# A change to a kernel

A Trainium2 kernel in raw Bass. Each change is traced through the code before it is run; then its result is given, and at the end why.

## The inputs

From the reference program:

~~~python
D_MODEL = 1024
BATCH = 1
SEQ = 256
DEPTH = 2
DEC_BATCH = 8
DEC_SEQ = 1
PAST_LEN = 256
PAGE_SIZE = 128
N_META = 16
N_A_LAYERS = DEPTH // 2
N_B_LAYERS = DEPTH - N_A_LAYERS
A_HEADS = 4
A_DK_TOT = D_MODEL // 2
A_DV_TOT = D_MODEL
A_DK = A_DK_TOT // A_HEADS
A_DV = A_DV_TOT // A_HEADS
A_GATE_RANK = 16
A_GATE_TAU = 16.0
A_CHUNK = 64
A_IN = 2 * A_DK_TOT + 2 * A_DV_TOT + A_GATE_RANK
B_HEADS = 16
B_HD = D_MODEL // B_HEADS
B_QBLOCK = 128
KV_IN = 2 * D_MODEL + B_HEADS
D_FF = ((8 * D_MODEL // 3 + 255) // 256) * 256
EPS = 1e-6
kernel_name = 'gla_fox_yoco_macaron_meta_step'
~~~

The reference program's inputs, by name, type and shape:

~~~text
x_prompt: float32 [1, 256, 1024]
x_sample: float32 [8, 1, 1024]
state_gla: float32 [1, 8, 4, 128, 256]
cache_k: float32 [20, 128, 16, 64]
cache_v: float32 [20, 128, 16, 64]
cache_logf: float32 [20, 128, 16]
page_table: int32 [8, 2]
meta_tokens: float32 [16, 1024]
norm_ffn1: float32 [2, 1024]
ffn1_w_gate: float32 [2, 1024, 2816]
ffn1_w_up: float32 [2, 1024, 2816]
ffn1_w_down: float32 [2, 2816, 1024]
norm_mix: float32 [2, 1024]
norm_ffn2: float32 [2, 1024]
ffn2_w_gate: float32 [2, 1024, 2816]
ffn2_w_up: float32 [2, 1024, 2816]
ffn2_w_down: float32 [2, 2816, 1024]
gla_w_in: float32 [1, 1024, 3088]
gla_w_alpha2: float32 [1, 16, 512]
gla_b_alpha: float32 [1, 512]
gla_g_head: float32 [1, 256]
gla_w_out: float32 [1, 1024, 1024]
kv_norm: float32 [1024]
kv_w_in: float32 [1024, 2064]
kv_b_f: float32 [16]
fox_w_q: float32 [1, 1024, 1024]
fox_w_out: float32 [1, 1024, 1024]
final_norm: float32 [1024]
~~~

## The kernel

This version passes the check below. Parts that the changes do not touch are left out, as marked.

~~~python
import concourse.bass as bass
from concourse import mybir
from contextlib import ExitStack
P = 128
D = 1024
KB = D // P
META, SEQ, SMP = 16, 256, 8
PRM = META + SEQ
TOK = PRM + SMP
FF = 2816
FB = FF // P
UPW = KB * P
DNT = FB // 2
DNW = DNT * P
SLOTS = 4
AH, DV = 4, 256
BH, HD = 16, 64
# ... lines 18 to 24 stand in the diff
for _name in ("ffn0", "gla", "ffn1", "kv", "ffn2", "fox", "ffn3"):
    if _name.startswith("ffn"):
# ... lines 27 to 33 left out
CHUNK0, UNIT0, COUNT, TILES, NEXT = {}, {}, {}, {}, {}
_c = _u = 0
for _i, (_name, _n, _t) in enumerate(SEGS):
# ... lines 37 to 41 left out
GAINS = ("ffn0", "gla", "ffn1", "kv", "ffn2", "fox", "ffn3", "final")
GAIN = {n: i for i, n in enumerate(GAINS)}
# ... lines 44 to 50 stand in the diff
    _at += _w
NCOL = _at
def misc_plan():
    first = [("stat", 0), ("stat", 1), ("a", 0)] + [("z", h) for h in range(AH)]
    gla = [("vt", i, h) for i in range(3) for h in range(2)] + [("vs", 0), ("vs", 1), ("ks", 0)]
# ... lines 56 to 61 left out
    for n in range(SMP):
        if n + 1 < SMP:
            gla += [("kv", n + 1, 0), ("kv", n + 1, 1)]
        if 1 <= n <= AH:
            gla += [("hn", n - 1)]
    gla += [("hns", 0)]
# ... lines 68 to 91 stand in the diff
    f32, f32r = mybir.dt.float32, mybir.dt.float32r
    i32, bf16 = mybir.dt.int32, mybir.dt.bfloat16
    ALU, ACT = mybir.AluOpType, mybir.ActivationFunctionType
    AX = mybir.AxisListType
    PLAN = misc_plan()
    n_phys = cache_k.shape[0]
    ctx = ExitStack()
    with ctx:
        def sb(name, shape, dt=f32, where=ctx):
            return where.enter_context(nc.sbuf_tensor(name, shape, dt))
        def sem(name):
            return ctx.enter_context(nc.semaphore(name))
        raw = [sb(f"raw{s}", [P, DNW]) for s in range(SLOTS)]
        w_hi = [sb(f"w_hi{s}", [P, DNW], f32r) for s in range(SLOTS)]
        w_lo = [sb(f"w_lo{s}", [P, DNW], f32r) for s in range(SLOTS)]
        X = sb("X", [P, KB, TOK])
        XG = sb("XG", [P, KB, TOK])
        XH = sb("XH", [P, KB, TOK], f32r)
        XL = sb("XL", [P, KB, TOK], f32r)
        RS = sb("RS", [P, TOK])
        rs_tmp = sb("rs_tmp", [P, TOK])
        SQ = sb("SQ", [P, 1, TOK])
# ... lines 114 to 122 stand in the diff
        CC = sb("CC", [BH, PRM])
        def part(name):
            return const[:, COL[name][0]:COL[name][1]]
        ident = part("ident")
# ... lines 127 to 132 stand in the diff
            g_s = sb("g_s", [P, 2, TOK], f32, s)
            sil = sb("sil", [P, 2, TOK], f32, s)
# ... lines 135 to 154 left out
        O = XG
# ... lines 156 to 158 left out
        OSQ = QKVR[:, 0:KB, :]
        RH = BB
# ... lines 161 to 173 stand in the diff
            LD = sb("LD", [P, 2 * P + 1], f32, s)
            SD = sb("SD", [P, 2 * P + 1], f32, s)
            PD = sb("PD", [P, 2 * P + 1], f32, s)
# ... lines 177 to 188 stand in the diff
        bank = [ctx.enter_context(nc.psum_tensor(f"bank{i}", [P, 512], f32)) for i in range(4)]
        misc = [ctx.enter_context(nc.psum_tensor(f"misc{i}", [P, 512], f32)) for i in range(3)] + bank
        held = ctx.enter_context(nc.psum_tensor("held", [P, 512], f32))
        raw_in = [sem(f"raw_in{s}") for s in range(SLOTS)]
        x_in, const_in = sem("x_in"), sem("const_in")
        hi_ready, lo_ready = sem("hi_ready"), sem("lo_ready")
        chunk_used = sem("chunk_used")
        bank_free = sem("bank_free")
        x_new = sem("x_new")
        ss_ready, rs_ready, rs_sq = sem("ss_ready"), sem("rs_ready"), sem("rs_sq")
        xg_ready, xh_ready, xl_ready = sem("xg_ready"), sem("xh_ready"), sem("xl_ready")
        g_ready, sil_ready, h_ready = sem("g_ready"), sem("sil_ready"), sem("h_ready")
        hh_ready, hid_ready = sem("hh_ready"), sem("hid_ready")
        misc_full = [sem(f"misc_full{i}") for i in range(7)]
        misc_free = [sem(f"misc_free{i}") for i in range(7)]
        held_full = sem("held_full")
        pool_step, dve_step, act_step = sem("pool_step"), sem("dve_step"), sem("act_step")
        a_ready, z_ready, l_ready = sem("a_ready"), sem("z_ready"), sem("l_ready")
        b_ready, d_ready, e_ready, m_ready, m_used = (sem(n) for n in (
            "b_ready", "d_ready", "e_ready", "m_ready", "m_used"))
        tok_ready, st_ready = sem("tok_ready"), sem("st_ready")
        ke_ready, sp_ready, sp_out = sem("ke_ready"), sem("sp_ready"), sem("sp_out")
        s_in = [sem(f"s_in{i}") for i in range(GSLOTS)]
        s_out = [sem(f"s_out{i}") for i in range(GSLOTS)]
        zero3, hi3, all3 = sem("zero3"), sem("hi3"), sem("all3")
        km_ready, s_ready, s_used = sem("km_ready"), sem("s_ready"), sem("s_used")
        o_ready, osq_ready, sr_ready = sem("o_ready"), sem("osq_ready"), sem("sr_ready")
        of_ready, oh_ready, ol_ready = sem("of_ready"), sem("oh_ready"), sem("ol_ready")
        rh_in, rh_out = sem("rh_in"), sem("rh_out")
        kvout, lf_in, lf_ready, lf_done = sem("kvout"), sem("lf_in"), sem("lf_ready"), sem("lf_done")
        ones_ready, ela_ready, qb_zero, fo_done = sem("ones_ready"), sem("ela_ready"), sem("qb_zero"), sem("fo_done")
# ... lines 220 to 226 stand in the diff
        tab_in, y_ready, y_done = sem("tab_in"), sem("y_ready"), sem("y_done")
        block = ctx.enter_context(nc.Block())
        def full(eng, key):
            b, n = PLAN[key]
            eng.wait_ge(misc_full[b], n + 1)
            return misc[b]
        def freed(ins, key):
            ins.then_inc(misc_free[PLAN[key][0]], 1)
# ... lines 235 to 249 stand in the diff
            use(n - 1, half, 1)
        @block.sync
        def _(sp):
            def load_pages():
                n = SMP * NPG
                sp.wait_ge(tab_in, 16)
                sp.wait_ge(x_new, 2 + KB * 4)
                for i in range(2 * n):
# ... lines 258 to 266 stand in the diff
                    sp.dma_start(PG[i % PAGES][:, :], (cache_k if i < n else cache_v)[page]).then_inc(page_in[i % PAGES], 16)
            sp.dma_start(const[:, :], small).then_inc(const_in, 16)
            sp.dma_start(X[:, :, :], x_all.rearrange("k p t -> p k t")).then_inc(x_in, 16)
            for s in range(SLOTS):
                sp.dma_start(raw[s][:, 0:UPW], up_w[s]).then_inc(raw_in[s], 16)
            for seg, n, tiles in SEGS:
                if tiles == DNT:
                    src, first = down_w, int(seg[3]) * 2 * KB
                elif seg.endswith("_up"):
                    src, first = up_w, int(seg[3]) * 2 * FB
                else:
                    src, first = mix_w, MIX0[seg]
# ... lines 279 to 294 left out
        def _(pool):
            steps = [0]
            def step(ins):
                steps[0] += 1
                ins.then_inc(pool_step, 1)
                pool.wait_ge(pool_step, steps[0])
# ... lines 301 to 343 left out
            pool.wait_ge(bank_free, SLOTS + UNIT0["kv_in"] + 16)
            pool.dma_start(k_out.rearrange("k p t -> p k t"), Kf[:, :, :]).then_inc(kvout, 16)
            pool.dma_start(v_out.rearrange("k p t -> p k t"), Vf[:, :, :]).then_inc(kvout, 16)
# ... lines 347 to 349 left out
            step(nc.gpsimd.memset(QB[:, :, :, :], 0.0))
            step(nc.gpsimd.memset(NM[:, :, :], 0.0))
# ... lines 352 to 357 stand in the diff
                pool.wait_ge(s_out[i], 16 * SMP // GSLOTS)
            pool.wait_ge(sp_out, 16)
            pool.wait_ge(kvout, 32)
            pool.wait_ge(lf_done, 16)
        @block.scalar
        def _(act):
            steps = [0]
            def step(ins):
                steps[0] += 1
                ins.then_inc(act_step, 1)
                act.wait_ge(act_step, steps[0])
            def split(seg, half, par):
                w = TILES[seg] * P
                for k in range(2):
                    s = 2 * par + k
                    c = half * 4 + (CHUNK0[seg] + s)
                    act.wait_ge(raw_in[s], half * 16 + 16 * (CHUNK0[seg] // 4 + 1))
                    act.wait_ge(chunk_used, c + 1)
                    nc.scalar.copy(w_hi[s][:, 0:w], raw[s][:, 0:w]).then_inc(hi_ready, 1)
# ... lines 377 to 431 left out
            for i in range(3):
                rows = P if i < 2 else META
# ... lines 434 to 460 left out
            for i in range(3):
                rows = P if i < 2 else META
# ... lines 463 to 468 left out
            for m in range(KB):
                prep("ffn2", m)
# ... lines 471 to 476 stand in the diff
                for i, (key, rows, src, dst) in enumerate((
                        (("s", h, 0), P, slice(0, P), PP[:, q, 0:P]),
# ... lines 479 to 483 left out
                    ins = nc.scalar.activation(dst, misc[PLAN[key][0]][0:rows, src], ACT.Exp,
                                               bias=NM[0:rows, q, i:i + 1], scale=HD ** -0.5,
# ... lines 486 to 515 stand in the diff
            norm_root(6)
        @block.vector
        def _(dve):
            steps = [0]
            def step(ins):
                steps[0] += 1
                ins.then_inc(dve_step, 1)
                dve.wait_ge(dve_step, steps[0])
            def split(seg, half, par):
                w = TILES[seg] * P
                for k in range(2):
                    s = 2 * par + k
                    c = half * 4 + (CHUNK0[seg] + s)
                    dve.wait_ge(hi_ready, c + 1)
                    nc.vector.tensor_tensor(w_lo[s][:, 0:w], raw[s][:, 0:w],
                                            w_hi[s][:, 0:w].bitcast(f32), ALU.subtract).then_inc(lo_ready, 1)
# ... lines 532 to 564 left out
            def scaled(seg, dst):
                def use(g, half, par):
                    for k in range(2):
                        dve.wait_ge(chunk_used, g * 2 + (SLOTS + CHUNK0[seg] + k + 1))
                        nc.vector.tensor_tensor(block_of(dst, g * 2 + k), bank[2 * par + k][:, 0:TOK], RS[:, :],
                                                ALU.mult).then_inc(bank_free, 1)
                return use
# ... lines 572 to 693 left out
                nc.vector.tensor_scalar(KM[:, n % 2, :], K3[:, :].bitcast(f32), part("sel")[0:96, n:n + 1], None,
                                        ALU.mult).then_inc(km_ready, 1)
# ... lines 696 to 700 left out
            def head_out(h):
                dve.wait_ge(rh_out, h + 1)
                for j in range(2):
                    step(nc.vector.tensor_tensor(O[:, 2 * h + j, 0:PRM], O[:, 2 * h + j, 0:PRM], RH[:, h, 0:PRM], ALU.mult))
                    nc.vector.scalar_tensor_tensor(O[:, 2 * h + j, 0:PRM], O[:, 2 * h + j, 0:PRM], part("ghead")[:, j:j + 1],
                                                   R[:, 2 * h + j, 0:PRM], ALU.mult, ALU.mult)
# ... lines 707 to 737 left out
            for j in range(2):
                own = heads(O[:, :, PRM:TOK])[:, :, j, :]
# ... lines 740 to 754 left out
            dve.wait_ge(rs_ready, 4)
# ... lines 756 to 761 left out
            dve.wait_ge(misc_free[PLAN[("f", 0)][0]], PLAN[("f", 0)][1] + 1)
            nc.vector.tensor_scalar(lt[:, 0, :], lt[:, 2, :], part("bf")[0:BH, :], None, ALU.add).then_inc(lf_in, 1)
            dve.wait_ge(l_ready, 2)
            step(nc.vector.tensor_scalar(lt[:, 0, :], lt[:, 0, :], 0.0, None, ALU.min))
            step(nc.vector.tensor_tensor(LG[:, :], lt[:, 0, :], lt[:, 1, :], ALU.subtract))
            nc.vector.tensor_tensor_scan(CC[:, :], ones[0:BH, :], LG[:, 0:PRM], 0.0, ALU.mult, ALU.add).then_inc(lf_ready, 1)
# ... lines 768 to 777 stand in the diff
                rows = CB[32 * k:32 * k + BH, :]
                step(nc.vector.tensor_copy(rows, C8[:, :]))
                if k < 2:
                    step(nc.vector.tensor_copy(part_f[:, :], rows))
                    step(nc.vector.tensor_tensor(C8[:, :], C8[:, :], part_f[:, :], ALU.subtract))
# ... lines 783 to 788 stand in the diff
            def maxima(h):
# ... lines 790 to 795 left out
                nc.vector.tensor_scalar(NM[:, q, 0:2], MX[:, q, 0:2], -(HD ** -0.5), None, ALU.mult).then_inc(nm_ready, 1)
                b = full(dve, ("s", h, 1))
# ... lines 798 to 811 stand in the diff
                b = full(dve, ("lown", 0))
                freed(nc.vector.tensor_tensor(own_t[:, 0, :], b[:, 0:SMP], part("own"), ALU.mult), ("lown", 0))
# ... lines 814 to 817 left out
            def sampled_scores():
                b = full(dve, ("sct", 0))
                step(nc.vector.tensor_tensor(own_t[:, 1, :], b[:, 2 * P:2 * P + SMP], part("own"), ALU.mult))
                step(nc.vector.reduce_sum(col[:, 2:3], own_t[:, 1, :], AX.X))
                nc.vector.scalar_tensor_tensor(SD[:, 2 * P:2 * P + 1], col[:, 2:3], HD ** -0.5, LD[:, 2 * P:2 * P + 1],
                                               ALU.mult, ALU.add)
                freed(nc.vector.scalar_tensor_tensor(SD[:, 0:2 * P], b[:, 0:2 * P], HD ** -0.5, LD[:, 0:2 * P],
                                                     ALU.mult, ALU.add), ("sct", 0))
                taken(dve, ("sct", 0))
                nc.vector.tensor_reduce(col[:, 0:1], SD[:, :], AX.X, ALU.max, negate=True).then_inc(sd_ready, 1)
            def sampled_probs():
                dve.wait_ge(pd_ready, 1)
                step(nc.vector.reciprocal(col[:, 3:4], col[:, 1:2]))
                step(nc.vector.tensor_scalar(PD[:, :], PD[:, :], col[:, 3:4], None, ALU.mult))
# ... lines 832 to 873 stand in the diff
            dve.wait_ge(rs_ready, 6)
            ffn(3, "final", 6)
            norm_square(6)
            dve.wait_ge(rs_ready, 7)
# ... lines 878 to 881 left out
        def _(pe):
            mm = nc.tensor.matmul
            def empty(key):
                b, n = PLAN[key]
                if n:
                    pe.wait_ge(misc_free[b], n)
                return misc[b]
            def filled(ins, key):
                ins.then_inc(misc_full[PLAN[key][0]], 1)
# ... lines 891 to 906 left out
            def down(n, stage):
                seg = f"ffn{n}_down"
# ... lines 909 to 917 left out
            def stat(n):
# ... lines 919 to 1049 left out
            pe.wait_ge(bank_free, SLOTS + UNIT0["kv_in"] + 16)
            token_major(Vf, ("fvt", "fvs"))
            pe.wait_ge(xl_ready, KB * 5)
            project("ffn2_up", XH, XL)
            down(2, 4)
# ... lines 1055 to 1095 stand in the diff
                    ins = nc.tensor.transpose(b[:, g * P:(g + 1) * P], LFp[:, g, :, :].rearrange("p n h -> p (n h)"), ident)
                filled(ins, ("lf", 0))
                b = empty(("lown", 0))
                filled(mm(b[:, 0:SMP], part("rep")[0:BH, :], LG[:, PRM:TOK], start=True, stop=True), ("lown", 0))
            def sampled_scores():
                pe.wait_ge(sc_ready, 1)
                b = empty(("sct", 0))
                for g in range(NPG):
                    nc.tensor.transpose(b[:, g * P:(g + 1) * P], SC[:, g, :, :].rearrange("p n h -> p (n h)"), ident)
                filled(nc.tensor.transpose(b[:, 2 * P:2 * P + SMP], SO[:, :], ident[0:SMP, 0:SMP]), ("sct", 0))
            def sampled_probs():
                pe.wait_ge(pe_ready, 1)
                b = empty(("pdt", 0))
# ... lines 1109 to 1141 stand in the diff
                nc.tensor.transpose(b[:, P:2 * P], PP[:, q, P:2 * P], ident)
                nc.tensor.transpose(b[:, 2 * P:PRM], PP[0:META, q, 3 * P:4 * P], ident[0:META, 0:META])
                nc.tensor.transpose(b[:, PRM:PRM + P], PP[:, q, 2 * P:3 * P], ident)
# ... lines 1145 to 1170 stand in the diff
            project("ffn3_up", XH, XL)
            down(3, 6)
            stat(6)
def constants():
# ... lines 1175 to 1177 left out
    own = (np.arange(P)[:, None] // BH == np.arange(SMP)[None, :]).astype(np.float32)
    rep = np.zeros((P, P), np.float32)
    rep[:BH] = (np.arange(BH)[:, None] == np.arange(P)[None, :] % BH)
# ... lines 1181 to 1187 stand in the diff
    import concourse.bacc as bacc
    from concourse.bass_utils import run_bass_kernel_spmd
# ... lines 1190 to 1233 left out
    def rows(name):
        return r[name].reshape(D, TOK).T
    y, k, v, lf = rows("y_out"), rows("k_out"), rows("v_out"), r["lf_out"].T
# ... lines 1237 to 1240 left out
~~~

## The check

Each version is built for the chip and then run in the instruction-level simulator with its race detector on. The run must end, and the outputs must be finite and agree with the reference within bounds. A version can fail by a data race, a semaphore race, a deadlock, NaN or inf, wrong values, a read of memory that it has not written, or a refusal by the build. The simulator fills memory that was never written with NaN and refuses most reads of bytes that still belong to an earlier tile.

## Change 1, to the kernel above

~~~diff
--- before.py
+++ after.py
@@ -18,7 +18,8 @@
 RANK = 16
 PAGE, NPG = 128, 2
 GSLOTS = 4
-PAGES = 6
+PAGES = 4
+VALUES = {SMP + 3: [0], SMP + 4: [1], SMP + 5: [2, 3], SMP + 6: [4, 5], SMP + 7: [6, 7]}
 EPS = 1e-6
 LEVELS = [1, 2, 4, 8, 16, 32, 64]
 SEGS = []
@@ -44,7 +45,7 @@
 STAGE = {"ffn0": 0, "gla": 1, "ffn1": 2, "kv": 3, "ffn2": 3, "fox": 4, "ffn3": 5, "final": 6}
 COL = {}
 _at = 0
-for _n, _w in (("ident", P), ("mean_d", P), ("mean_dv", P), ("tri", P), ("own", SMP), ("sel", SMP), ("rep", P), ("pick", BH),
+for _n, _w in (("ident", P), ("mean_d", P), ("mean_dv", P), ("tri", P), ("own", SMP), ("sel", SMP), ("hsel", BH), ("quad", 4), ("rep", P), ("pick", BH),
                ("gain", 8 * KB), ("ghead", 2), ("balpha", AH), ("bf", 1), ("walpha2", 4 * P),
                ("wa", KB * RANK), ("wf", KB * BH)):
     COL[_n] = (_at, _at + _w)
@@ -68,24 +69,38 @@
     middle = [("stat", 2), ("stat", 3), ("f", 0)]
     middle += [("fvt", i, h) for i in range(3) for h in range(2)] + [("fvs", 0), ("fvs", 1)]
     middle += [("stat", 4)]
-    fox = [("s", 0, 0), ("s", 0, 1)]
+    fox = [("qt", 0), ("qt", 1), ("s", 0, 0), ("s", 0, 1)]
     for h in range(BH):
         if h + 1 < BH:
             fox += [("s", h + 1, 0), ("s", h + 1, 1)]
-        if h < BH // 2:
-            fox += [("kt", 2 * h, 0), ("kt", 2 * h, 1), ("pt", h), ("kt", 2 * h + 1, 0), ("kt", 2 * h + 1, 1)]
-        elif h == BH // 2:
-            fox += [("lf", 0), ("lown", 0), ("pt", h), ("sct", 0)]
-        elif h == BH // 2 + 1:
-            fox += [("pt", h), ("pdt", 0)]
-        else:
-            fox += [("pt", h)]
+        if h < SMP:
+            fox += [("qb", h, 0), ("qb", h, 1)]
+        elif h == SMP:
+            fox += [("lf", 0), ("lown", 0)]
+        elif h == SMP + 1:
+            fox += [("sct", 0)]
+        elif h == SMP + 2:
+            fox += [("pdt", 0)]
+        fox += [("pt", h)]
+    fox += [("u", n, k) for n in range(SMP) for k in range(2)]
     last = [("stat", 5), ("stat", 6)]
     count, plan = [0] * 7, {}
-    for part, ring in ((first, 3), (gla, 7), (middle, 3), (fox, 5), (last, 3)):
+    for part, ring in ((first, 3), (gla, 7), (middle, 3)):
         for i, k in enumerate(part):
             plan[k] = (i % ring, count[i % ring])
             count[i % ring] += 1
+    side = 0
+    for k in fox + last:
+        if k[0] == "s":
+            b = k[2]
+        elif k[0] == "pt":
+            b = 2
+        elif k[0] == "stat":
+            b = 0
+        else:
+            b, side = 3 + side % 2, side + 1
+        plan[k] = (b, count[b])
+        count[b] += 1
     return plan
 def build(nc, x_all, up_w, down_w, mix_w, small, level_masks, state_in, cache_k, cache_v, cache_f, table,
           y_out, k_out, v_out, lf_out, state_prompt, state_sample):
@@ -114,9 +129,6 @@
         SS = sb("SS", [P, TOK])
         const = sb("const", [P, NCOL])
         tab = sb("tab", [1, SMP * NPG], i32)
-        KVf = sb("KVf", [P, 2 * KB, TOK])
-        Kf, Vf = KVf[:, 0:KB, :], KVf[:, KB:2 * KB, :]
-        Vtok = sb("Vtok", [P, 3, D])
         Vs = sb("Vs", [SMP, D])
         ones = sb("ones", [P, PRM])
         LG = sb("LG", [BH, TOK])
@@ -127,6 +139,10 @@
         gain = part("gain")
         wa = part("wa").rearrange("p (k r) -> p k r", k=KB)
         wf = part("wf").rearrange("p (k r) -> p k r", k=KB)
+        inner = ctx.enter_context(ExitStack())
+        KVf = sb("KVf", [P, 2 * KB, TOK], f32, inner)
+        Vtok = sb("Vtok", [P, 3, D], f32, inner)
+        Kf, Vf = KVf[:, 0:KB, :], KVf[:, KB:2 * KB, :]
         with ExitStack() as s:
             HH = sb("HH", [P, FB, TOK], f32r, s)
             HL = sb("HL", [P, FB, TOK], f32r, s)
@@ -161,13 +177,14 @@
         with ExitStack() as s:
             Qf = sb("Qf", [P, KB, TOK], f32, s)
             PP = sb("PP", [P, 2, P + 2 * P + PRM], f32, s)
-            PTs = sb("PTs", [P, 2, PRM + 144 + META], f32, s)
+            PTH = sb("PTH", [P, 2, PRM + 144 + META], f32r, s)
+            PTL = sb("PTL", [P, 2, PRM + 144 + META], f32r, s)
+            VH = sb("VH", [P, 3, D], f32r, s)
             NM = sb("NM", [P, 2, 3], f32, s)
             MX = sb("MX", [P, 2, 3], f32, s)
             RW = sb("RW", [P, 2, 3], f32, s)
             QB = sb("QB", [P, KB, SMP, 2], f32, s)
             PG = [sb(f"PG{i}", [P, D], f32, s) for i in range(PAGES)]
-            KT = sb("KT", [P, 2, KB, P], f32, s)
             LFp = sb("LFp", [P, NPG, SMP, BH], f32, s)
             SC = sb("SC", [P, NPG, SMP, BH], f32, s)
             SO = sb("SO", [SMP, P], f32, s)
@@ -177,12 +194,22 @@
             own_t = sb("own_t", [P, 2, SMP], f32, s)
             PM = sb("PM", [P, SMP], f32, s)
             col = sb("col", [P, 4], f32, s)
-            PDT = sb("PDT", [P, NPG, P], f32, s)
             PMT = sb("PMT", [SMP, P], f32, s)
             CB = sb("CB", [3 * 32, PRM], bf16, s)
             pick = sb("pick", [3 * 32, BH], bf16, s)
             ident_b = sb("ident_b", [P, P], bf16, s)
             tri_b = sb("tri_b", [P, P], bf16, s)
+        with inner:
+            pass
+        with ExitStack() as s:
+            KVr = sb("KVr", [P, 2 * KB, TOK], f32r, s)
+            VL = sb("VL", [P, 3, D], f32r, s)
+        KL, KH = KVr[:, 0:KB, 0:PRM], KVr[:, KB:2 * KB, 0:PRM]
+        QH, QL = XH, XL
+        Q3, sel_r = w_hi[2][0:64, 0:D], w_lo[3][0:64, D + 2 * P:D + 2 * P + SMP]
+        VpH, VpL = (w_hi[2], w_hi[3]), (w_lo[2], w_lo[3])
+        PDT = [t[:, D:D + 2 * P].rearrange("p (n x h) -> p n x h", n=SMP, x=2) for t in (w_hi[3], w_lo[3])]
+        UM = Qf[:, :, :].rearrange("p k t -> p (k t)")[:, 0:2 * D].rearrange("p (g c) -> p g c", g=2)
         CD = PD
         lt = Qf[0:BH, 0:3, :]
         C8, part_f = PP[0:BH, 0, 0:PRM], PP[0:BH, 1, 0:PRM]
@@ -220,7 +247,12 @@
         qb_ready, nm_ready, p_ready, pn_ready = sem("qb_ready"), sem("nm_ready"), sem("p_ready"), sem("pn_ready")
         pt_ready, fo_ready = sem("pt_ready"), sem("fo_ready")
         page_in = [sem(f"page_in{i}") for i in range(PAGES)]
-        qk_done = sem("qk_done")
+        own_done, k_used = sem("own_done"), sem("k_used")
+        kh_ready, kl_ready, qh_ready, ql_ready, vh_ready, vl_ready = (sem(n) for n in (
+            "kh_ready", "kl_ready", "qh_ready", "ql_ready", "vh_ready", "vl_ready"))
+        q3_zero, q3h_ready, q3_ready, sel_ready = (sem(n) for n in ("q3_zero", "q3h_ready", "q3_ready", "sel_ready"))
+        pth_ready, ptl_ready, pdh_ready = sem("pth_ready"), sem("ptl_ready"), sem("pdh_ready")
+        vph_ready, vpl_ready, um_ready, uo_done = (sem(n) for n in ("vph_ready", "vpl_ready", "um_ready", "uo_done"))
         lfp_in, sc_ready, sd_ready, pd_ready, pe_ready, pv_done = (sem(n) for n in (
             "lfp_in", "sc_ready", "sd_ready", "pd_ready", "pe_ready", "pv_done"))
         po_read, masks_in = sem("po_read"), sem("masks_in")
@@ -235,15 +267,20 @@
         def taken(eng, key):
             b, n = PLAN[key]
             eng.wait_ge(misc_free[b], n + 1)
+        def page_used(eng, i):
+            if i % NPG:
+                full(eng, ("u", i // NPG, 1))
+            else:
+                eng.wait_ge(pv_done, i // NPG + 1)
         def in_pairs(eng, seg, split, use):
             n = COUNT[seg] // 2
-            with eng.Fori(0, (n - 2) // 2) as i:
-                split(seg, i, 1)
+            half = (n - 2) // 2
+            split(seg, 0, 1)
+            with eng.Fori(0, half) as i:
                 use(i * 2, i, 0)
                 split(seg, i + 1, 0)
                 use(i * 2 + 1, i, 1)
-            half = (n - 2) // 2
-            split(seg, half, 1)
+                split(seg, i + 1, 1)
             use(n - 2, half, 0)
             if NEXT[seg]:
                 split(NEXT[seg], 0, 0)
@@ -258,9 +295,9 @@
                     if i >= PAGES:
                         j = i - PAGES
                         if j < n:
-                            full(sp, ("kt", j, 1))
+                            sp.wait_ge(k_used, j + 1)
                         else:
-                            sp.wait_ge(pv_done, (j - n) // NPG + 1)
+                            sp.wait_ge(vpl_ready, j - n + 1)
                     page = sp.value_load(tab[0:1, i % n:i % n + 1], min_val=0, max_val=n_phys - 1)
                     if i < n:
                         sp.dma_start(LFp[:, i % NPG, i // NPG, :], cache_f[page]).then_inc(lfp_in, 16)
@@ -352,6 +389,8 @@
             step(nc.gpsimd.memset(MX[:, :, :], 0.0))
             step(nc.gpsimd.memset(RW[:, :, :], 1.0))
             pool.sem_inc(qb_zero, 1)
+            pool.wait_ge(bank_free, SLOTS + UNIT0["fox_q"] + KB)
+            nc.gpsimd.memset(Q3.bitcast(f32), 0.0).then_inc(q3_zero, 1)
             square_sum(5)
             square_sum(6)
             for i in range(GSLOTS):
@@ -471,6 +510,8 @@
             act.wait_ge(lf_ready, 1)
             ffn(2)
             norm_root(4)
+            act.wait_ge(kvout, 32)
+            nc.scalar.copy(KH, Kf[:, :, 0:PRM]).then_inc(kh_ready, 1)
             in_pairs(act, "fox_q", split, lambda g, half, par: None)
             def attend(h):
                 q = h % 2
@@ -486,30 +527,56 @@
                                                accum_out=RW[0:rows, q, i:i + 1])
                     if i:
                         freed(ins, key)
-            def keys_transposed(i):
-                b = full(act, ("kt", i, 0))
+            def probs_high(h):
+                b = full(act, ("pt", h))
+                nc.scalar.copy(PTH[:, h % 2, 0:PRM + 144], b[:, 0:PRM + 144])
+                nc.scalar.copy(PTH[0:META, h % 2, PRM + 144:], b[0:META, PRM + 144:PRM + 144 + META]).then_inc(pth_ready, 1)
+            def page_high(i):
+                j = SMP * NPG + i
+                act.wait_ge(page_in[j % PAGES], 16 * (j // PAGES + 1))
                 if i >= 2:
-                    act.wait_ge(qk_done, i - 1)
-                freed(nc.scalar.copy(KT[:, i % 2, 0:4, :], b[:, :].rearrange("p (j s) -> p j s", j=4)), ("kt", i, 0))
+                    page_used(act, i - 2)
+                nc.scalar.copy(VpH[i % 2][:, 0:D], PG[j % PAGES][:, :]).then_inc(vph_ready, 1)
+            def head_out(h):
+                act.wait_ge(fo_done, h + 1)
+                r = slice(HD * (h % 2), HD * (h % 2 + 1))
+                nc.scalar.copy(XG[r, h // 2, 0:PRM], bank[2 + h % 2][r, 0:PRM]).then_inc(po_read, 1)
+            act.wait_ge(bank_free, SLOTS + UNIT0["fox_q"] + KB)
+            for m in range(0, KB, 2):
+                nc.scalar.copy(QH[:, m:m + 2, :], Qf[:, m:m + 2, :]).then_inc(qh_ready, 1)
+            nc.scalar.copy(sel_r, part("sel")[0:64, :]).then_inc(sel_ready, 1)
+            act.wait_ge(q3_zero, 1)
+            for k in range(2):
+                b = full(act, ("qt", k))
+                nc.scalar.copy(Q3[0:SMP, k * 512:(k + 1) * 512], b[0:SMP, :]).then_inc(q3h_ready, 1)
             attend(0)
+            nc.scalar.copy(VH[:, 0:2, :], Vtok[:, 0:2, :])
+            nc.scalar.copy(VH[0:META, 2, :], Vtok[0:META, 2, :]).then_inc(vh_ready, 1)
             for h in range(BH):
+                if h:
+                    probs_high(h - 1)
                 if h + 1 < BH:
                     attend(h + 1)
-                if h < BH // 2:
-                    keys_transposed(2 * h)
-                b = full(act, ("pt", h))
                 if h >= 2:
-                    act.wait_ge(fo_done, h - 1)
-                nc.scalar.copy(PTs[:, h % 2, 0:PRM + 144], b[:, 0:PRM + 144])
-                freed(nc.scalar.copy(PTs[0:META, h % 2, PRM + 144:PRM + 144 + META],
-                                     b[0:META, PRM + 144:PRM + 144 + META]), ("pt", h))
-                if h < BH // 2:
-                    keys_transposed(2 * h + 1)
-                if h == BH // 2:
+                    head_out(h - 2)
+                if h == SMP + 1:
                     act.wait_ge(sd_ready, 1)
                     nc.scalar.activation(PD[:, :], SD[:, :], ACT.Exp, bias=col[:, 0:1], accum_out=col[:, 1:2]).then_inc(pd_ready, 1)
+                if h == SMP + 2:
+                    b = full(act, ("pdt", 0))
+                    for g in range(NPG):
+                        nc.scalar.copy(PDT[g][:, :, 0, :], b[:, g * P:(g + 1) * P].rearrange(
+                            "p (n h) -> p n h", n=SMP)).then_inc(pdh_ready, 1)
+                for n in VALUES.get(h, []):
+                    page_high(2 * n)
+                    page_high(2 * n + 1)
+            probs_high(BH - 1)
+            head_out(BH - 2)
+            head_out(BH - 1)
+            act.wait_ge(po_read, BH)
             act.wait_ge(of_ready, 2)
-            nc.scalar.copy(HH[:, 0:KB, :], XG[:, :, :]).then_inc(oh_ready, 1)
+            for m in range(0, KB, 2):
+                nc.scalar.copy(HH[:, m:m + 2, :], XG[:, m:m + 2, :]).then_inc(oh_ready, 1)
             in_pairs(act, "fox_out", split, lambda g, half, par: [prep("ffn3", 2 * g + k) for k in range(2)])
             norm_root(5)
             ffn(3)
@@ -768,10 +835,8 @@
             prep_all("ffn2")
             ffn(2, "fox", 4)
             norm_square(4)
-            dve.wait_ge(rs_ready, 5)
-            in_pairs(dve, "fox_q", split, scaled("fox_q", Qf))
-            dve.wait_ge(bank_free, SLOTS + UNIT0["fox_q"] + KB)
-            dve.wait_ge(qb_zero, 1)
+            dve.wait_ge(kh_ready, 1)
+            nc.vector.tensor_tensor(KL, Kf[:, :, 0:PRM], KH.bitcast(f32), ALU.subtract).then_inc(kl_ready, 1)
             step(nc.vector.tensor_scalar(C8[:, :], CC[:, :], -(HD ** 0.5), None, ALU.mult))
             step(nc.vector.memset(CB[:, :], 0.0))
             for k in range(3):
@@ -783,6 +848,15 @@
             nc.vector.tensor_copy(pick[:, :], part("pick")[0:96, :])
             nc.vector.tensor_copy(ident_b[:, :], ident)
             nc.vector.tensor_copy(tri_b[:, :], part("tri")).then_inc(qb_ready, 1)
+            dve.wait_ge(rs_ready, 5)
+            in_pairs(dve, "fox_q", split, scaled("fox_q", Qf))
+            dve.wait_ge(bank_free, SLOTS + UNIT0["fox_q"] + KB)
+            def queries_low(m):
+                dve.wait_ge(qh_ready, m // 2 + 1)
+                nc.vector.tensor_tensor(QL[:, m:m + 2, :], Qf[:, m:m + 2, :], QH[:, m:m + 2, :].bitcast(f32),
+                                        ALU.subtract).then_inc(ql_ready, 1)
+            queries_low(0)
+            dve.wait_ge(qb_zero, 1)
             for e in range(2):
                 r = slice(HD * e, HD * (e + 1))
                 nc.vector.tensor_copy(QB[r, :, :, e], Qf[r, :, PRM:TOK]).then_inc(qb_ready, 1)
@@ -798,14 +872,41 @@
                 step(nc.vector.reduce_max(MX[0:META, q, 2:3], b[0:META, 0:PRM], AX.X))
                 nc.vector.tensor_scalar(NM[0:META, q, 2:3], MX[0:META, q, 2:3], -(HD ** -0.5), None,
                                         ALU.mult).then_inc(nm_ready, 1)
-            def keys_transposed(i):
-                b = full(dve, ("kt", i, 1))
-                if i >= 2:
-                    dve.wait_ge(qk_done, i - 1)
-                freed(nc.vector.tensor_copy(KT[:, i % 2, 4:8, :], b[:, :].rearrange("p (j s) -> p j s", j=4)), ("kt", i, 1))
+            def probs_low(h):
+                b = misc[PLAN[("pt", h)][0]]
+                dve.wait_ge(pth_ready, h + 1)
+                for rows, c in ((P, slice(0, PRM + 144)), (META, slice(PRM + 144, PRM + 144 + META))):
+                    ins = nc.vector.tensor_tensor(PTL[0:rows, h % 2, c], b[0:rows, c], PTH[0:rows, h % 2, c].bitcast(f32),
+                                                  ALU.subtract)
+                freed(ins, ("pt", h))
+            def normalize(h):
+                q = h % 2
+                taken(dve, ("s", h, 1))
+                step(nc.vector.reciprocal(RW[:, q, :], RW[:, q, :]))
+                nc.vector.tensor_scalar(PP[:, q, 0:P], PP[:, q, 0:P], RW[:, q, 0:1], None, ALU.mult)
+                nc.vector.tensor_scalar(PP[:, q, P:3 * P], PP[:, q, P:3 * P], RW[:, q, 1:2], None, ALU.mult)
+                nc.vector.tensor_scalar(PP[0:META, q, 3 * P:], PP[0:META, q, 3 * P:], RW[0:META, q, 2:3], None,
+                                        ALU.mult).then_inc(pn_ready, 1)
+            def page_scores(n):
+                for i in (2 * n, 2 * n + 1):
+                    dve.wait_ge(page_in[i % PAGES], 16 * (i // PAGES + 1))
+                for k in range(2):
+                    b = full(dve, ("qb", n, k))
+                    for i in (2 * n, 2 * n + 1):
+                        c = PG[i % PAGES][:, k * 512:(k + 1) * 512]
+                        ins = nc.vector.tensor_tensor(c, c, b[:, :], ALU.mult)
+                    freed(ins, ("qb", n, k))
+                taken(dve, ("qb", n, 1))
+                for i in (2 * n, 2 * n + 1):
+                    nc.vector.reduce_sum(SC[:, i % NPG, n, :], PG[i % PAGES][:, :].rearrange("p (h d) -> p h d", h=BH),
+                                         AX.X).then_inc(k_used, 1)
+            def page_low(i):
+                dve.wait_ge(vph_ready, i + 1)
+                nc.vector.tensor_tensor(VpL[i % 2][:, 0:D], PG[(SMP * NPG + i) % PAGES][:, :], VpH[i % 2][:, 0:D].bitcast(f32),
+                                        ALU.subtract).then_inc(vpl_ready, 1)
             def sampled_scores_out():
-                dve.wait_ge(qk_done, SMP * NPG + 1)
-                nc.vector.tensor_copy(SC[:, :, :, :].rearrange("p g n h -> p (g n h)"), held[:, 0:2 * P])
+                dve.wait_ge(own_done, 1)
+                dve.wait_ge(k_used, SMP * NPG)
                 nc.vector.tensor_copy(SO[:, :], held[0:SMP, 2 * P:3 * P]).then_inc(sc_ready, 1)
                 b = full(dve, ("lf", 0))
                 freed(nc.vector.tensor_copy(LD[:, 0:2 * P], b[:, 0:2 * P]), ("lf", 0))
@@ -832,42 +933,67 @@
                 nc.vector.tensor_scalar(PM[:, :], part("own"), PD[:, 2 * P:2 * P + 1], None, ALU.mult).then_inc(pe_ready, 1)
             def sampled_probs_out():
                 b = full(dve, ("pdt", 0))
-                nc.vector.tensor_copy(PDT[:, :, :], b[:, 0:2 * P].rearrange("p (g c) -> p g c", g=NPG))
-                freed(nc.vector.tensor_copy(PMT[:, :], b[0:SMP, 2 * P:3 * P]), ("pdt", 0))
+                dve.wait_ge(pdh_ready, NPG)
+                nc.vector.tensor_copy(PMT[:, :], b[0:SMP, 2 * P:3 * P])
+                for g in range(NPG):
+                    ins = nc.vector.tensor_tensor(PDT[g][:, :, 1, :], b[:, g * P:(g + 1) * P].rearrange("p (n h) -> p n h", n=SMP),
+                                                  PDT[g][:, :, 0, :].bitcast(f32), ALU.subtract)
+                freed(ins, ("pdt", 0))
+            def own_heads(n):
+                r = slice(32 * (n % 4), 32 * (n % 4 + 1))
+                for k in range(2):
+                    b = full(dve, ("u", n, k))
+                    own = part("hsel")[0:32, k * BH // 2:(k + 1) * BH // 2].unsqueeze(2).to_broadcast([32, BH // 2, HD])
+                    freed(nc.vector.tensor_tensor(UM[r, n // 4, k * 512:(k + 1) * 512].rearrange("p (h d) -> p h d", d=HD),
+                                                  b[0:32, :].rearrange("p (h d) -> p h d", d=HD), own, ALU.mult), ("u", n, k))
+            for k in range(2):
+                dve.wait_ge(q3h_ready, k + 1)
+                c = slice(k * 512, (k + 1) * 512)
+                b = misc[PLAN[("qt", k)][0]]
+                freed(nc.vector.tensor_tensor(Q3[32:32 + SMP, c], b[0:SMP, :], Q3[0:SMP, c].bitcast(f32), ALU.subtract), ("qt", k))
             maxima(0)
+            for m in range(2, KB, 2):
+                queries_low(m)
+            dve.wait_ge(vh_ready, 1)
+            nc.vector.tensor_tensor(VL[:, 0:2, :], Vtok[:, 0:2, :], VH[:, 0:2, :].bitcast(f32), ALU.subtract)
+            nc.vector.tensor_tensor(VL[0:META, 2, :], Vtok[0:META, 2, :], VH[0:META, 2, :].bitcast(f32),
+                                    ALU.subtract).then_inc(vl_ready, 1)
             for h in range(BH):
-                q = h % 2
+                if h:
+                    probs_low(h - 1)
+                normalize(h)
                 if h + 1 < BH:
                     maxima(h + 1)
-                if h < BH // 2:
-                    keys_transposed(2 * h)
-                if h == BH // 2:
+                if h < SMP:
+                    page_scores(h)
+                if h == SMP:
                     sampled_scores_out()
-                if h == BH // 2 + 1:
+                if h == SMP + 1:
+                    sampled_scores()
+                if h == SMP + 2:
                     sampled_probs()
-                taken(dve, ("s", h, 1))
-                step(nc.vector.reciprocal(RW[:, q, :], RW[:, q, :]))
-                nc.vector.tensor_scalar(PP[:, q, 0:P], PP[:, q, 0:P], RW[:, q, 0:1], None, ALU.mult)
-                nc.vector.tensor_scalar(PP[:, q, P:3 * P], PP[:, q, P:3 * P], RW[:, q, 1:2], None, ALU.mult)
-                nc.vector.tensor_scalar(PP[0:META, q, 3 * P:], PP[0:META, q, 3 * P:], RW[0:META, q, 2:3], None,
-                                        ALU.mult).then_inc(pn_ready, 1)
-                if h < BH // 2:
-                    keys_transposed(2 * h + 1)
-                if h == BH // 2:
-                    sampled_scores()
-                if h == BH // 2 + 1:
                     sampled_probs_out()
-                if q:
-                    dve.wait_ge(fo_done, h + 1)
-                    nc.vector.tensor_copy(XG[:, h // 2, 0:PRM], bank[2 + h // 2 % 2][:, 0:PRM]).then_inc(po_read, 1)
-            dve.wait_ge(pv_done, SMP)
-            ov = held[:, 0:KB * SMP * 2].rearrange("p (k n e) -> p k n e", k=KB, e=2)
+                for n in VALUES.get(h, []):
+                    page_low(2 * n)
+                    if n:
+                        own_heads(n - 1)
+                    page_low(2 * n + 1)
+            probs_low(BH - 1)
+            own_heads(SMP - 1)
+            dve.wait_ge(uo_done, 2)
+            step(nc.vector.tensor_copy(SD[:, 0:KB * SMP], held[:, 0:KB * SMP]))
+            pages = SD[:, 0:KB * SMP].rearrange("p (g k n) -> p g k n", g=2, k=KB)
+            ov = held[:, 2 * P:3 * P].rearrange("p (k g n e) -> p g k n e", k=KB, g=2, e=2)
             for e in range(2):
                 r = slice(HD * e, HD * (e + 1))
-                ins = nc.vector.tensor_copy(XG[r, :, PRM:TOK], ov[r, :, :, e])
-                (ins.then_inc(of_ready, 1) if e else None)
-            dve.wait_ge(oh_ready, KB // 2 + 1)
-            nc.vector.tensor_tensor(HL[:, 0:KB, :], XG[:, :, :], HH[:, 0:KB, :].bitcast(f32), ALU.subtract).then_inc(ol_ready, 1)
+                for g in range(2):
+                    ins = nc.vector.tensor_tensor(XG[r, :, PRM + 4 * g:PRM + 4 * (g + 1)], ov[r, g, :, :, e], pages[r, g, :, :],
+                                                  ALU.add)
+            ins.then_inc(of_ready, 1)
+            for m in range(0, KB, 2):
+                dve.wait_ge(oh_ready, KB // 2 + m // 2 + 1)
+                nc.vector.tensor_tensor(HL[:, m:m + 2, :], XG[:, m:m + 2, :], HH[:, m:m + 2, :].bitcast(f32),
+                                        ALU.subtract).then_inc(ol_ready, 1)
             in_pairs(dve, "fox_out", split, lambda g, half, par: [
                 residual("fox_out", 5, 1.0, "ffn3", 2 * g + k, 2 * par + k) for k in range(2)])
             norm_square(5)
@@ -1055,41 +1181,42 @@
             stat(4)
             pe.wait_ge(xl_ready, KB * 6)
             project("fox_q", XH, XL)
-            pe.wait_ge(qb_ready, 3)
+            pe.wait_ge(bank_free, SLOTS + UNIT0["fox_q"] + KB)
+            for k in range(2):
+                b = empty(("qt", k))
+                for j in range(4):
+                    ins = nc.tensor.transpose(b[0:SMP, j * P:(j + 1) * P], Qf[:, 4 * k + j, PRM:TOK], ident)
+                filled(ins, ("qt", k))
+            pe.wait_ge(qb_ready, 1)
+            pe.wait_ge(kl_ready, 1)
             def scores(h):
                 r = slice(HD * (h % 2), HD * (h % 2 + 1))
+                pe.wait_ge(ql_ready, h // 4 + 1)
                 for i in range(3):
                     rows = P if i < 2 else META
                     keys = min((i + 1) * P, PRM)
                     b = empty(("s", h, i // 2)) if i != 1 else b
                     out = b[0:rows, (P if i == 1 else 0):(P if i == 1 else 0) + keys]
-                    mm(out, Qf[r, h // 2, i * P:i * P + rows], Kf[r, h // 2, 0:keys], start=True, stop=False)
+                    for qp, kp, first in ((QH, KH, True), (QL, KH, False), (QH, KL, False)):
+                        mm(out, qp[r, h // 2, i * P:i * P + rows], kp[r, h // 2, 0:keys], start=first, stop=False)
                     mm(out, pick[:, h:h + 1].to_broadcast([96, rows]), CB[:, 0:keys], start=False, stop=False)
                     diag = b[0:rows, (P if i == 1 else 0) + i * P:(P if i == 1 else 0) + keys]
                     ins = mm(diag, ident_b[0:rows, 0:rows], tri_b[0:rows, 0:rows], start=False, stop=True)
                     if i:
                         filled(ins, ("s", h, i // 2))
-            def transpose_keys(i):
-                pe.wait_ge(page_in[i % PAGES], 16 * (i // PAGES + 1))
-                for half in range(2):
-                    b = empty(("kt", i, half))
-                    for k in range(4):
-                        j = 4 * half + k
-                        ins = nc.tensor.transpose(b[:, k * P:(k + 1) * P], PG[i % PAGES][:, j * P:(j + 1) * P], ident)
-                    filled(ins, ("kt", i, half))
-            def page_scores(i):
-                taken(pe, ("kt", i, 0))
-                taken(pe, ("kt", i, 1))
-                n, g = i // NPG, i % NPG
-                for j in range(KB):
-                    at = g * P + n * BH + 2 * j
-                    ins = mm(held[:, at:at + 2], KT[:, i % 2, j, :], QB[:, j, n, :], start=True, stop=True)
-                ins.then_inc(qk_done, 1)
+            def queries(n):
+                taken(pe, ("qt", 1))
+                pe.wait_ge(sel_ready, 1)
+                for k in range(2):
+                    b = empty(("qb", n, k))
+                    filled(mm(b[:, :], sel_r[:, n:n + 1].to_broadcast([64, P]), Q3[:, k * 512:(k + 1) * 512],
+                              start=True, stop=True), ("qb", n, k))
             def own_scores():
+                pe.wait_ge(qb_ready, 3)
                 own_s = held[0:SMP, 2 * P:3 * P].rearrange("p (n j e) -> p n j e", n=SMP, e=2)
                 for j in range(KB):
                     ins = mm(own_s[:, :, j, :], Kf[:, j, PRM:TOK], QB[:, j, :, :], start=True, stop=True)
-                ins.then_inc(qk_done, 1)
+                ins.then_inc(own_done, 1)
                 pe.wait_ge(lfp_in, 16 * SMP * NPG)
                 b = empty(("lf", 0))
                 for g in range(NPG):
@@ -1109,33 +1236,32 @@
                 for g in range(NPG):
                     nc.tensor.transpose(b[:, g * P:(g + 1) * P], PD[:, g * P:(g + 1) * P], ident)
                 filled(nc.tensor.transpose(b[0:SMP, 2 * P:3 * P], PM[:, :], ident), ("pdt", 0))
+            def own_values():
+                taken(pe, ("pdt", 0))
+                for j in range(KB):
+                    mm(held[:, 2 * P + j * 2 * SMP:2 * P + (j + 1) * 2 * SMP], Vs[:, j * P:(j + 1) * P],
+                       PMT[:, :].rearrange("p (n h) -> p n h", n=SMP)[:, :, 2 * j:2 * j + 2], start=True, stop=True)
             def page_values(n):
-                first = SMP * NPG + n * NPG
-                for i in (first, first + 1):
-                    pe.wait_ge(page_in[i % PAGES], 16 * (i // PAGES + 1))
+                for i in (2 * n, 2 * n + 1):
+                    pe.wait_ge(vpl_ready, i + 1)
+                    g = i % NPG
+                    for k in range(2):
+                        b = empty(("u", n, k))
+                        probs = PDT[g][:, n, :, :].rearrange("p x h -> p (x h)")
+                        mm(b[0:32, :], probs, VpH[i % 2][:, k * 512:(k + 1) * 512], start=g == 0, stop=False)
+                        ins = mm(b[0:32, :], probs, VpL[i % 2][:, k * 512:(k + 1) * 512], start=False, stop=g == 1)
+                        if g:
+                            filled(ins, ("u", n, k))
+                    if g == 0:
+                        ins.then_inc(pv_done, 1)
+            def sampled_outputs(g):
+                taken(pe, ("u", 4 * g + 3, 1))
                 for j in range(KB):
-                    out = held[:, (j * SMP + n) * 2:(j * SMP + n) * 2 + 2]
-                    h = slice(n * BH + 2 * j, n * BH + 2 * j + 2)
-                    for g in range(NPG):
-                        mm(out, PG[(first + g) % PAGES][:, j * P:(j + 1) * P], PDT[:, g, h], start=g == 0, stop=False)
-                    ins = mm(out, Vs[:, j * P:(j + 1) * P], PMT[:, h], start=False, stop=True)
-                ins.then_inc(pv_done, 1)
-            half = BH // 2
-            scores(0)
-            for h in range(BH):
+                    at = (g * KB + j) * 4
+                    ins = mm(held[:, at:at + 4], UM[:, g, j * P:(j + 1) * P], part("quad"), start=True, stop=True)
+                ins.then_inc(uo_done, 1)
+            def transpose_probs(h):
                 q = h % 2
-                if h + 1 < BH:
-                    scores(h + 1)
-                if h < half:
-                    transpose_keys(2 * h)
-                    if h:
-                        page_scores(2 * h - 1)
-                if h == half:
-                    page_scores(2 * h - 1)
-                    own_scores()
-                if h >= half + 2:
-                    taken(pe, ("pdt", 0))
-                    page_values(h - half - 2)
                 pe.wait_ge(pn_ready, h + 1)
                 b = empty(("pt", h))
                 nc.tensor.transpose(b[:, 0:P], PP[:, q, 0:P], ident)
@@ -1145,26 +1271,43 @@
                 nc.tensor.transpose(b[:, PRM + P:PRM + 144], PP[0:META, q, 4 * P:5 * P], ident[0:META, 0:META])
                 filled(nc.tensor.transpose(b[0:META, PRM + 144:PRM + 144 + META], PP[0:META, q, 5 * P:5 * P + META],
                                            ident[0:META, 0:META]), ("pt", h))
-                if h < half:
-                    transpose_keys(2 * h + 1)
-                    page_scores(2 * h)
-                if h == half:
+            def values(h):
+                q = h % 2
+                taken(pe, ("pt", h))
+                pe.wait_ge(vl_ready, 1)
+                if h >= 2:
+                    pe.wait_ge(po_read, h - 1)
+                out = bank[2 + q]
+                v = slice(h // 2 * P, (h // 2 + 1) * P)
+                for vp, pp, k in ((VH, PTH, 0), (VH, PTL, 1), (VL, PTH, 2)):
+                    mm(out[:, 0:PRM], vp[:, 0, v], pp[:, q, 0:PRM], start=k == 0, stop=False)
+                    mm(out[:, P:PRM], vp[:, 1, v], pp[:, q, PRM:PRM + 144], start=False, stop=False)
+                    ins = mm(out[:, 2 * P:PRM], vp[0:META, 2, v], pp[0:META, q, PRM + 144:], start=False, stop=k == 2)
+                ins.then_inc(fo_done, 1)
+            scores(0)
+            for h in range(BH):
+                if h + 1 < BH:
+                    scores(h + 1)
+                if h:
+                    values(h - 1)
+                if h < SMP:
+                    queries(h)
+                if h == SMP:
+                    own_scores()
+                if h == SMP + 1:
                     sampled_scores()
-                if h == half + 1:
+                if h == SMP + 2:
                     sampled_probs()
-                taken(pe, ("pt", h))
-                if q == 0 and h >= 4:
-                    pe.wait_ge(po_read, h // 2 - 1)
-                out = bank[2 + h // 2 % 2][HD * q:HD * (q + 1), :]
-                v = slice(h * HD, (h + 1) * HD)
-                mm(out[:, 0:PRM], Vtok[:, 0, v], PTs[:, q, 0:PRM], start=True, stop=False)
-                mm(out[:, P:PRM], Vtok[:, 1, v], PTs[:, q, PRM:PRM + 144], start=False, stop=False)
-                mm(out[:, 2 * P:PRM], Vtok[0:META, 2, v], PTs[0:META, q, PRM + 144:PRM + 144 + META],
-                   start=False, stop=True).then_inc(fo_done, 1)
-            taken(pe, ("pdt", 0))
-            page_values(SMP - 2)
-            page_values(SMP - 1)
-            pe.wait_ge(ol_ready, KB // 2 + 1)
+                transpose_probs(h)
+                if h == SMP + 2:
+                    own_values()
+                if h == SMP + 7:
+                    sampled_outputs(0)
+                for n in VALUES.get(h, []):
+                    page_values(n)
+            values(BH - 1)
+            sampled_outputs(1)
+            pe.wait_ge(ol_ready, KB)
             project("fox_out", HH, HL, 5)
             stat(5)
             pe.wait_ge(xl_ready, KB * 7)
@@ -1181,7 +1324,9 @@
     tri = np.where(t > s, np.float32(-1e30), np.float32(0))
     masks = np.stack([(s // (2 * l) == t // (2 * l)) & (s % (2 * l) < l) & (t % (2 * l) >= l) for l in LEVELS], 1)
     return {"ident": eye, "mean_d": np.full((P, P), 1.0 / D, np.float32), "mean_dv": np.full((P, P), 1.0 / DV, np.float32),
-            "tri": tri, "own": own, "sel": (np.arange(96)[:, None] % 32 == np.arange(SMP)[None, :]).astype(np.float32), "rep": rep,
+            "tri": tri, "own": own,
+            "hsel": (np.arange(P)[:, None] % BH == np.arange(BH)[None, :]).astype(np.float32),
+            "quad": (np.arange(P)[:, None] // 32 == np.arange(4)[None, :]).astype(np.float32), "sel": (np.arange(96)[:, None] % 32 == np.arange(SMP)[None, :]).astype(np.float32), "rep": rep,
             "pick": (np.arange(96)[:, None] % 32 == np.arange(BH)[None, :]).astype(np.float32)}, masks.astype(np.float32)
 def kernel(**inputs):
     import numpy as np
~~~

### Trace

1. The hunks, in order.
 - `PAGES` goes from 6 to 4, and `VALUES` schedules value pages at h = 11..15.
 - Constants `hsel` and `quad` are new. The plan is re-cut: "s" on misc 0/1, "pt" on 2, the rest alternating on 3/4, "stat" on 0.
 - `KVf` and `Vtok` move to `inner`. `PTs`, `KT` and `PDT` go; `PTH`, `PTL`, `VH`, `KVr` and `VL` arrive. `QH`/`QL` alias XH/XL, `UM` aliases Qf, and Q3, the page halves and PDT lie in weight slots 2/3.
 - New semaphores; `in_pairs` is rotated; SP's page waits change; Pool zeroes Q3.
 - ACT, DVE and PE attention is rewritten in split f32r, and page scores move to DVE.
 - The final HH/HL split is by pairs.

2. `in_pairs`. Old order: split(0,1), use(0), split(1,0), use(1), split(1,1), and so on. New order: split(0,1) before the loop, then use, split(i+1,0), use, split(i+1,1). The sequence is identical. `NEXT` is split only with par 0, so slots 2 and 3 stay idle until fox_out.

3. Space. Added: PTH and PTL 6912 B against PTs 3456, and VH 12288. Removed: two pages 8192, KT 8192, PDT 1024. The net is negative by 1664 B, and the constants add 80 B. KVr and VL have the sizes of KVf and Vtok, in the space `inner` releases.

4. Does KVr destroy live K or V? KH lies over Vf. ACT first does `act.wait_ge(kvout, 32)`, both output DMAs in full, and has passed ffn(2), whose matmuls follow `token_major(Vf...)` on PE. KL lies over Kf, columns 0:PRM only, and DVE subtracts in place at equal indices after `kh_ready`. `own_scores` reads Kf columns PRM:TOK, which stay untouched. VL over Vtok is also in place, after `vh_ready`; PE waits `vl_ready`. Clean.

5. Weight-slot aliases. A fox_q block uses columns 0:1024 of 1408. PDT takes 1024:1280 of w_hi[3] and w_lo[3]; sel_r takes 1280:1288 of w_lo[3]. Q3 is w_hi[2], rows 0:64. Pool's memset waits for `bank_free` at the end of fox_q, ACT waits `q3_zero`, and DVE waits `q3h_ready` before rows 32:40. PE reads after `taken(pe, ("qt", 1))` and `sel_ready`. Row n plus row 32+n gives the high and low query. Could page_high(0) overwrite Q3 early? It runs at h=11, after ACT's `full(act, ("pdt", 0))`, which PE fills after queries(7).

6. Plan counts. Side keys are qt0/qt1 on 3/4, eight qb pairs on 3/4, lf 3, lown 4, sct 3, pdt 4, then each u pair on 3/4. PE issues them in that order. "s" and "pt" rise with h. stat 5 and 6 both use bank 0 after s(15,0), whose free comes from `attend`. Bank 2/3 outputs are misc 5/6, which fox leaves alone.

7. First trips. PE scores(0) needs `ql_ready` 1, issued before maxima(0). scores(1) needs the s(0,*) frees by attend(0), which needs maxima(0). DVE then waits vh_ready, which ACT raises after attend(0). DVE h=0: normalize(0), maxima(1), page_scores(0); PE reaches queries(0) without needing those scores. PE h=1: values(0) needs pt 0 freed by probs_low(0), which needs pth_ready 1 from ACT h=1. There is no cycle. attend(2) rewrites PP[0] and RW[0] after probs_high(0) has seen PE's transposes.

8. PTH reuse. probs_high(2) at ACT h=3 follows head_out(0) at h=2, which waited fo_done 1. PTL follows through `pth_ready`. PE values(h) waits `po_read >= h-1`, and that is head_out(h-2) on the same bank. For h=15 it needs 14; ACT supplies head_out(13) at h=15.

9. K pages. `page_in` value is 16*(i//4+1). SP reloading page i+4 waits `k_used >= i+1`, attached to the reduction that last reads it. For i=16, j=12 needs 13; for i=20, `vpl_ready` 1; for i=31, j-n=11 needs 12. The in-place multiply by the query broadcast uses one PSUM and one SBUF input, legal for VectorE. Sum over d gives SC[token, g, n, h], the layout the old copy gave. lfp_in reaches 256 at i=15, needed by PE at h=8 after DVE's page_scores(7); reachable.

10. Middle trips h=8..10. own_scores raises own_done; DVE reads held. sct is filled at h=9, and ACT's Exp at h=9 waits sd_ready from DVE h=9. At h=10 PE waits pe_ready after scores(11), so DVE's maxima(11) is satisfied first. DVE waits `pdh_ready` 2 before reading bank 4, so ACT and DVE do not read that bank together, a collision the Trainium skill's PSUM page warns about even for reads. pt and qt have the same guard.

11. Value pages. page_high(2) waits pv_done 1, page_high(3) waits u(0,1) full; each is raised by the PE call at h=11. page_values(1) needs own_heads(0), placed between page_low(2) and page_low(3); page_low(2) does not need page_values(1). At h=13, page_high(6) waits pv_done 3, from page_values(2), which needs own_heads(1) after page_low(4). For g=1 the repeated `empty` asks a count already met, and start is false, so the bank keeps its accumulation. At h=15 sampled_outputs(0) needs own_heads(3), issued at h=14. own_heads(7) runs after probs_low(15), and sampled_outputs(1) follows values(15). No cycle.

12. UM over Qf is 2048 of 2240 floats. First write is at h=12; Qf's readers (QH, QL, QB, qt) are all behind `qh_ready` and `q3h_ready`. Rows x*16+h are masked by hsel, quad sums each 32 rows, and all 128 rows are written before each read. held columns (g, k, n) for pages and (k, n, e) for own match the two views. Pages are copied to SD first, so the final add has only one PSUM input.

13. Tail. of_ready reaches 2 and po_read 16 before HH is written over Qf/UM. oh_ready waits run 5..8, ol_ready ends at 8 = `KB`. HL covers bytes up to 33600, over VH, last read by values(15), ordered by fo_done and po_read.

14. The Pool guard before the QB and NM memsets, and the position of `load_pages`, are left out. The printed lines give no contradiction: DVE still waits `qb_zero`, and the old page wait also needed PE work after fox_q. SP's x_new guard does not depend on where PG lies.

15. Weighing: no fault survives. The riskiest access is page_high(0) into w_hi[2] over Q3, closed by ACT's `full(act, ("pdt", 0))` at h=10. The forecast is a pass, with left-out guards and builder rules on f32r operands as the remaining doubt.

Verdict before the run: it passes the check (chance of passing: 77 in 100).

### Result

The version passed the check.

## Why change 1 passed

A near version failed with a data race:

~~~text
RaceCondition: Single-core race (core 0)
READ(XG) without proper synchronization with prior op WRITE(XG) which is Activation instruction #601, but this READ is only synchronized with Activation instructions through #600.
Prior Instruction I-2641 : ACT TensorCopy wait:S[fo_done]>=15 out=[dt.float32@XG_set+1960:[[2240, 64], [1, 272]]] in=[dt.float32@bank2_set:[[512, 64], [1, 272]]]  update:S[po_read]++1
Current Instruction I-2645 : ACT TensorCopy wait:S[of_ready]>=2 out=[dt.float32r@HH_set:[[6160, 128], [1, 2240]]] in=[dt.float32@XG_set:[[2240, 128], [1, 2240]]]  update:S[oh_ready]++1
~~~

From that version to this one:

~~~diff
--- before.py
+++ after.py
@@ -574,6 +574,8 @@
             head_out(BH - 2)
             head_out(BH - 1)
+            act.wait_ge(po_read, BH)
             act.wait_ge(of_ready, 2)
-            nc.scalar.copy(HH[:, 0:KB, :], XG[:, :, :]).then_inc(oh_ready, 1)
+            for m in range(0, KB, 2):
+                nc.scalar.copy(HH[:, m:m + 2, :], XG[:, m:m + 2, :]).then_inc(oh_ready, 1)
             in_pairs(act, "fox_out", split, lambda g, half, par: [prep("ffn3", 2 * g + k) for k in range(2)])
             norm_root(5)
@@ -989,6 +991,8 @@
                                                   ALU.add)
             ins.then_inc(of_ready, 1)
-            dve.wait_ge(oh_ready, KB // 2 + 1)
-            nc.vector.tensor_tensor(HL[:, 0:KB, :], XG[:, :, :], HH[:, 0:KB, :].bitcast(f32), ALU.subtract).then_inc(ol_ready, 1)
+            for m in range(0, KB, 2):
+                dve.wait_ge(oh_ready, KB // 2 + m // 2 + 1)
+                nc.vector.tensor_tensor(HL[:, m:m + 2, :], XG[:, m:m + 2, :], HH[:, m:m + 2, :].bitcast(f32),
+                                        ALU.subtract).then_inc(ol_ready, 1)
             in_pairs(dve, "fox_out", split, lambda g, half, par: [
                 residual("fox_out", 5, 1.0, "ffn3", 2 * g + k, 2 * par + k) for k in range(2)])
@@ -1304,5 +1308,5 @@
             values(BH - 1)
             sampled_outputs(1)
-            pe.wait_ge(ol_ready, KB // 2 + 1)
+            pe.wait_ge(ol_ready, KB)
             project("fox_out", HH, HL, 5)
             stat(5)
~~~

The easiest place to break is the hand-over of XG inside the ScalarE queue. `head_out(14)` and `head_out(15)` write columns `0:PRM`, and the next ACT copies read the same XG blocks into HH. `act.wait_ge(of_ready, 2)` does not cover those writes: DVE raises it after `uo_done`, and on PE the last `values` call waits only `po_read` 14, which is `head_out(13)`.

The version closes this with `act.wait_ge(po_read, BH)`. Each `head_out` adds 1, so 16 means that all sixteen copies have completed. DVE's later XG reads inherit this through `oh_ready`.

The near version lacked that line. Its message names the pair: the write waiting `S[fo_done]>=15` at `XG_set+1960` (7 × 280, so `head_out(14)`) and the HH copy waiting `S[of_ready]>=2`, synchronized only through #600 while the write is #601. Splitting the HH copy by pairs adds no wait for the XG writes.

The deciding rule, that queue order does not make a same-engine write visible to a following read, comes from the message. The Trainium skill's VectorE page agrees: it reports stale same-engine reads on trn2, among them a ScalarE accumulator output used as the next op's `scale`. This XG pair on a chip is not run.

The trace in hindsight. No step decided it: the pass rests on all of them, and the access that failed in the near version was never named as a hazard. Step 13 cites "po_read 16", but only as a guard on HH over Qf/UM; it leaves out ACT's own read of XG after `head_out(14)` and `head_out(15)`. Step 15 calls page_high(0) the riskiest access.

Step 12 is false in "all behind `qh_ready` and `q3h_ready`": the QL and QB reads of Qf are DVE's own earlier instructions, signalled by `ql_ready` and `qb_ready`.

The space sum (−1664 B, +80 B), the page counts 13, 1 and 12, and the waits 5..8 recount correctly. Step 14 rested on left-out lines; the result settles them, and the f32r operand doubt, for this build and simulator only.

To carry over. When a change moves a buffer's writes onto the engine that next reads it, check for a wait on the count of the last write; a semaphore raised by another engine may cover only earlier ones, as `of_ready` did here.
